# A change to a kernel

A Trainium2 kernel in Tile for eight cores. Each change is traced through the code before it is run; then its result is given, and at the end why.

## The inputs

From the reference program:

~~~python
D_MODEL = 1024
BATCH = 1
SEQ = 1024
DEPTH = 1
DEC_BATCH = 1
DEC_SEQ = 512
PAST_LEN = 128
GRID_W = 64
N_MEM = 256
EPS = 1e-6
POOL_GROUPS = 4
POOL_GROUP_DIM = D_MODEL // 8
POOL_WIDTH = POOL_GROUPS * POOL_GROUP_DIM
POOL_WINDOWS = (2, 4, 8, 16)
N_HEADS = 8
N_KV_HEADS = 2
HEAD_DIM = 64
ATTN_WIDTH = N_HEADS * HEAD_DIM
KV_WIDTH = N_KV_HEADS * HEAD_DIM
AXIS_DIM = HEAD_DIM // 2
ROPE_THETA = 10000.0
Q_BLOCK = 128
N_X_HEADS = 4
X_HEAD_DIM = D_MODEL // 8
X_WIDTH = N_X_HEADS * X_HEAD_DIM
N_BRANCH = 3
BRANCH_WIDTH = 512
IN_WIDTHS = (POOL_WIDTH, POOL_WIDTH, ATTN_WIDTH, KV_WIDTH, KV_WIDTH, ATTN_WIDTH, X_WIDTH, X_WIDTH, N_BRANCH * D_MODEL)
IN_DIM = 2 * POOL_WIDTH + 2 * ATTN_WIDTH + 2 * KV_WIDTH + 2 * X_WIDTH + N_BRANCH * D_MODEL
kernel_name = "hybrid_pool_gqa_xattn_gated_encoder"
_drawn_inputs = setup_float32
def setup_float32(seed: int = 0) -> dict:
    key = jax.random.key(0)
    ks = jax.random.split(key, 20)
    f32 = jnp.float32
    nrm = lambda k, shape, s: (jax.random.normal(k, shape, f32) * s).astype(f32)
    return {
        "x_prompt": nrm(ks[0], (BATCH, SEQ, D_MODEL), 1.0),
        "x_sample": nrm(ks[1], (DEC_BATCH, DEC_SEQ, D_MODEL), 1.0),
        "mem_prompt": nrm(ks[2], (BATCH, N_MEM, D_MODEL), 1.0),
        "mem_sample": nrm(ks[3], (DEC_BATCH, N_MEM, D_MODEL), 1.0),
        "ln_pre": 1.0 + nrm(ks[4], (D_MODEL,), 0.02),
        "ln_post": 1.0 + nrm(ks[5], (D_MODEL,), 0.02),
        "ln_mem": 1.0 + nrm(ks[6], (D_MODEL,), 0.02),
        "w_in": nrm(ks[7], (D_MODEL, IN_DIM), D_MODEL ** -0.5),
        "b_merge": nrm(ks[8], (N_BRANCH, D_MODEL), 0.01),
        "q_norm": 1.0 + nrm(ks[9], (HEAD_DIM,), 0.02),
        "k_norm": 1.0 + nrm(ks[10], (HEAD_DIM,), 0.02),
        "w_pool": nrm(ks[11], (POOL_GROUPS, POOL_GROUP_DIM, POOL_GROUP_DIM), POOL_GROUP_DIM ** -0.5),
        "pool_scale": 1.0 + nrm(ks[12], (POOL_WIDTH,), 0.1),
        "w_mem_kv": nrm(ks[13], (D_MODEL, 2 * X_WIDTH), D_MODEL ** -0.5),
        "w_branch": nrm(ks[14], (N_BRANCH, BRANCH_WIDTH, D_MODEL), BRANCH_WIDTH ** -0.5),
        "w_out": nrm(ks[15], (D_MODEL, D_MODEL), D_MODEL ** -0.5),
    }
def setup_float32(seed=0):
    import zlib
    import numpy as np
    out = dict(_drawn_inputs(seed))
    spreads = {}
    factors = {'ln_pre': 2.683,
     'ln_post': 10.634,
     'ln_mem': 8.0,
     'b_merge': 23.477,
     'q_norm': 8.0,
     'k_norm': 8.0}
    for name, (base, spread) in spreads.items():
        noise = np.random.default_rng([zlib.crc32(name.encode()), seed]).standard_normal(out[name].shape)
        drawn = base * np.exp(spread * noise) if base else spread * noise
        out[name] = __import__('jax').numpy.asarray(drawn.astype(out[name].dtype))
    for name, factor in factors.items():
        out[name] = (out[name] * factor).astype(out[name].dtype)
    return out
def setup_inputs():
    return {k: jnp.asarray(v).astype(jnp.bfloat16) for k, v in setup_float32(0).items()}
~~~

## The kernel

This version passes the check below.

~~~python
import numpy as np
import ml_dtypes
from concourse import bass, mybir
from concourse.libnrt import PhysicalAddress, get_dma_mask_from_physical, logical_to_physical_core_id
from concourse.kernels.custom_comms.operand import DstId, remote_transfer
F32, BF, FH = mybir.dt.float32, mybir.dt.bfloat16, mybir.dt.float16
ACT = mybir.ActivationFunctionType
ALU = mybir.AluOpType
AX = mybir.AxisListType
EPS = 1e-6
P = 128
NTAB = 640
POOL_W = (2, 4, 8, 16)
NB = 11
INFLIGHT = 3
FIRST = 2
def input_shard_spec():
    return {
        "x_prompt": (None, ("core_a", "core_b", "hbm"), None),
        "x_sample": (None, ("core_a", "core_b", "hbm"), None),
        "mem_prompt": (None, "hbm", None),
        "mem_sample": (None, "hbm", None),
    }
def _tables():
    tab = np.zeros((8, P, NTAB), np.float32)
    inv = 10000.0 ** (-np.arange(0, 32, 2, dtype=np.float64) / 32)
    cnt = np.zeros((8, P, 4, 192), np.float32)
    mask = np.ones((8, P, 2), np.float32)
    for r in range(8):
        row = np.concatenate([2 * r + np.arange(128) // 64, np.full(64, r)])
        col = np.concatenate([np.arange(128) % 64, np.arange(64)])
        ang = np.concatenate([row[:, None] * inv, col[:, None] * inv], axis=1)
        d = np.arange(P) % 64
        tab[r, :, 0:192] = np.cos(ang)[:, d // 2].T
        tab[r, :, 192:384] = np.sin(ang)[:, d // 2].T
        dd = np.arange(64)
        sgn = np.where(dd % 2 == 0, -1.0, 1.0)
        c = np.cos(ang)[:, dd // 2]
        s = np.sin(ang)[:, dd // 2] * sgn
        tab[r, :, 384:448] = c[:128]
        tab[r, :, 448:512] = s[:128]
        tab[r, :64, 512:576] = c[128:]
        tab[r, :64, 576:640] = s[128:]
        mask[r, :, 0] = r > 0
        mask[r, :, 1] = r < 7
        for g, w in enumerate(POOL_W):
            for base, n, L, o in ((r * 128, 128, 1024, 0), (r * 64, 64, 512, 128)):
                t = base + np.arange(n)
                lo = np.clip(t - w // 2, 0, L)
                hi = np.clip(t + (w - 1 - w // 2) + 1, 0, L)
                cnt[r, :, g, o:o + n] = 1.0 / (hi - lo)
    return tab.astype(np.float16), np.concatenate([cnt.reshape(8, P, 768), mask], 2).astype(np.float16)
def _consts():
    rot = np.zeros((P, P))
    for i in range(64):
        rot[2 * i + 1, 2 * i] = -1.0
        rot[2 * i, 2 * i + 1] = 1.0
    b = np.zeros((P, 2))
    b[:64, 0] = 1
    b[64:, 1] = 1
    half = np.concatenate([np.eye(P), rot], 1).astype(np.float16)
    bf = np.concatenate([np.eye(P), b], 1).astype(ml_dtypes.bfloat16)
    return np.concatenate([half.view(np.uint16), bf.view(np.uint16)], 1).view(np.float16)
def kernel(tc, ins, outs):
    from contextlib import ExitStack
    with ExitStack() as es:
        _body(tc, tc.nc, ins, outs, es)
def _send_to_zero(tc, tcc, sem, recv, src):
    for arm in tc.SwitchCoreId([mybir.EngineType.Pool], n=512):
        base = arm.logical - arm.logical % 8
        rank = arm.logical % 8
        phys = [logical_to_physical_core_id((base + r) % 128, arm.node_id_4, trn_type="TRN2") for r in range(8)]
        assert phys[rank] == arm.pa.phys
        pa = PhysicalAddress.from_phys(phys[0])
        masks = [get_dma_mask_from_physical(p, phys[0]) for p in phys]
        if rank == 0:
            tcc.wait_entry_barrier(synchronizes=[])
            tcc.wait_inc(sem, sum(bin(m).count("1") for m in masks[1:]), acquire=[recv])
        else:
            tcc.remote_dma(recv[:, rank, :], src, remote_sem=sem, pid=pa.pnc, routing_id=arm.pa.rid, dma_engine_mask=masks[rank])
def _body(tc, nc, ins, outs, es):
    V, S, G_, T, D = nc.vector, nc.scalar, nc.gpsimd, nc.tensor, nc.sync
    tabs, cnts = _tables()
    tab_d = nc.inline_tensor(tabs, name="tab_c")
    cnt_d = nc.inline_tensor(cnts, name="cnt_c")
    c16_d = nc.inline_tensor(_consts(), name="c16_c")
    ps_np = np.concatenate([np.tile(np.eye(64), (2, 2)), np.tile(np.eye(32), (4, 4))], 1).astype(np.float32)
    pair_d = nc.inline_tensor(ps_np, name="pair_c")
    pool = es.enter_context(tc.sbuf_pool(name="sb", bufs=1))
    ring = es.enter_context(tc.sbuf_pool(name="ring", bufs=NB))
    wk = es.enter_context(tc.sbuf_pool(name="wk", bufs=2))
    sm = es.enter_context(tc.sbuf_pool(name="sm", bufs=4))
    pz = es.enter_context(tc.psum_pool(name="pz", bufs=2))
    pS = es.enter_context(tc.psum_pool(name="pS", bufs=2))
    pT = es.enter_context(tc.psum_pool(name="pT", bufs=2))
    x_p, x_s = ins["x_prompt"], ins["x_sample"]
    w_in, w_mem, w_br, w_out = ins["w_in"], ins["w_mem_kv"], ins["w_branch"], ins["w_out"]
    xa = wk.tile([P, 1024], BF, tag="xin", name="xa")
    xb = wk.tile([P, 1024], BF, tag="xin", name="xb")[0:64, :]
    c16 = pool.tile([P, 386], FH, name="c16")
    tab = pool.tile([P, NTAB], FH, name="tab")
    vrow0 = pool.tile([8, P], BF, name="vrow0")
    vrow1 = pool.tile([9, P], BF, name="vrow1")
    vrow2 = pool.tile([28, P], BF, name="vrow2")
    gk = pool.tile([P, 64], BF, name="gk")
    wkv = pool.tile([P, 8, 256], BF, name="wkv")
    cnt = pool.tile([P, 770], FH, name="cnt")
    wp = pool.tile([P, 4, 128], BF, name="wp")
    groups = ((1, 0, 64), (0, 0, 64), (0, 64, 32), (0, 96, 32))
    lnps = {n: pool.tile([P, 8 * n], BF, name=f"lnps{n}") for n in (64, 32)}
    xres = [pool.tile([P, 8 * n], BF, name=f"xres{i}") for i, (_, _, n) in enumerate(groups)]
    pair = pool.tile([P, 2 * P], F32, name="pair")
    def row(ap):
        return ap.rearrange("(o p) -> o p", o=1)
    D.dma_start(out=xa[:], in_=x_p[0, :, :])
    D.dma_start(out=xb, in_=x_s[0, :, :])
    D.dma_start(out=c16[:], in_=c16_d[:, :])
    S.dma_start(out=vrow0[:], in_=ins["ln_pre"].rearrange("(o p) -> o p", p=P))
    S.preload_act_table(ACT.Exp)
    warm = pool.tile([P, 128], BF, name="warm")
    V.memset(warm[:], 0.0)
    wps = pz.tile([P, 128], F32, tag="z", name="wps")
    chunks = {}
    order = []
    def cols(src):
        v = src.rearrange("(k p) c -> p k c", p=P)
        return [(lambda t, h=h: t[:, :, h * 256:(h + 1) * 256], v[:, :, h * 256:(h + 1) * 256]) for h in range(2)]
    def win(c0):
        return cols(w_in[:, c0:c0 + 512])
    def rows(src):
        v = src.rearrange("(g p) c -> p g c", p=P)
        return [(lambda t, h=h: t[:, :, h * 512:(h + 1) * 512], v[:, :, h * 512:(h + 1) * 512]) for h in range(2)]
    state = {"next": 0}
    flow = []
    def paced(ins_):
        if len(flow) >= INFLIGHT:
            tc.add_manual_dep(ins_.ins, flow[-INFLIGHT].ins.name,
                              mybir.DependencyInfo(mybir.DependencyClass.Sync, mybir.DependencyReason.DATA), reason="bounded DMA queue")
        flow.append(ins_)
    def extra_loads(name):
        if name == "xg":
            D.dma_start(out=vrow2[0:24, :], in_=ins["b_merge"].rearrange("n (o p) -> (n o) p", p=P))
            D.dma_start(out=vrow2[24:28, :], in_=ins["pool_scale"].rearrange("(o p) -> o p", p=P))
            D.dma_start(out=cnt[:], in_=cnt_d[bass.ds(pid, 1), :, :].rearrange("o p c -> (o p) c"))
        elif name == "pg":
            D.dma_start(out=wp[:], in_=ins["w_pool"].rearrange("g c d -> c g d"))
        elif name in ("m1", "m2"):
            n = 64 if name == "m1" else 32
            D.dma_start(out=lnps[n][:], in_=ins["ln_post"].rearrange("(b c) -> b c", c=8 * n).unsqueeze(1).to_broadcast([P // n, n, 8 * n]))
        elif name in ("m3", "m4", "m5", "b0"):
            i = ("m3", "m4", "m5", "b0").index(name)
            o, t0, n = groups[i]
            D.dma_start(out=xres[i][:], in_=(x_p, x_s)[o][0, t0:t0 + n, :].rearrange("t (b c) -> b t c", c=8 * n))
        elif name == "b1":
            D.dma_start(out=pair[:], in_=pair_d[:, :])
    def load_mem():
        for t, cond, src in zip(mems, (pid % 4 < 2, pid % 4 > 1), ("mem_prompt", "mem_sample")):
            D.dma_start(out=t[:], in_=ins[src][0, :, :], cond=cond)
    def load_next():
        if state["next"] >= len(order):
            return
        name, srcs, shape = order[state["next"]]
        state["next"] += 1
        t = ring.tile(shape, BF, tag="w", name="w_" + name)
        for sl, src in srcs:
            paced(D.dma_start(out=sl(t), in_=src))
        chunks[name] = t
        extra_loads(name)
    wkv_src = w_in[:, 1536:1792].rearrange("(k p) c -> p k c", p=P)
    paced(D.dma_start(out=wkv[:], in_=wkv_src))
    z_shape, b_shape = [P, 8, 512], [P, 4, 1024]
    wq = chunks["q"] = ring.tile(z_shape, BF, tag="w", name="w_q")
    (sl, src), (sl1, src1) = win(1024)
    paced(D.dma_start(out=sl(wq), in_=src))
    D.dma_start(out=gk[:], in_=row(ins["k_norm"]).to_broadcast([P, 64]))
    pid = D.partition_id()
    ppid = G_.partition_id()
    D.dma_start(out=tab[:, 384:640], in_=tab_d[bass.ds(pid, 1), :, 384:640].rearrange("o p c -> (o p) c"))
    paced(D.dma_start(out=sl1(wq), in_=src1))
    D.dma_start(out=vrow1[8:9, :].rearrange("o (r d) -> o r d", r=2), in_=row(ins["q_norm"]).unsqueeze(1).to_broadcast([1, 2, 64]))
    D.dma_start(out=vrow1[0:8, :], in_=ins["ln_mem"].rearrange("(o p) -> o p", p=P))
    D.dma_start(out=tab[:, 0:384], in_=tab_d[bass.ds(pid, 1), :, 0:384].rearrange("o p c -> (o p) c"))
    order += [("ag", win(1792), z_shape), ("pi", win(0), z_shape)]
    order += [("mem", [(lambda t, h=h: t[:, :, h * 256:(h + 1) * 256],
                        w_mem[:, bass.ds((pid // 4) * 256 + h * 512, 256)].rearrange("(k p) c -> p k c", p=P)) for h in range(2)], z_shape)]
    order += [("xq", win(2304), z_shape), ("xg", win(2816), z_shape), ("pg", win(512), z_shape)]
    order += [(f"m{i}", win(3328 + 512 * i), z_shape) for i in range(6)]
    order += [("b0", rows(w_br[0]), b_shape)]
    order += [("b1", [(lambda t, h=h: t[h * 64:(h + 1) * 64], w_br[1, h * 256:(h + 1) * 256].rearrange("(g d) c -> d g c", d=64)) for h in range(2)], b_shape)]
    order += [("b2", rows(w_br[2]), b_shape)]
    order += [(f"o{i}", cols(w_out[:, 512 * i:512 * i + 512]), z_shape) for i in range(2)]
    load_next()
    ident = c16[:, 0:128]
    rot = c16[:, 128:256]
    identb = c16[:, 256:384].bitcast(BF)
    bones = c16[:, 384:386].bitcast(BF)
    mhalf = pool.tile([P, 16], F32, name="mhalf")
    G_.memset(mhalf[:], -0.5)
    mems = [pool.tile([P, 1024], BF, name=f"mem{i}") for i in range(2)]
    for t in mems:
        V.memset(t[:], 0.0)
    load_mem()
    for _ in range(NB - FIRST):
        load_next()
    with tc.manual_schedule(engines={mybir.EngineType.PE, mybir.EngineType.Activation, mybir.EngineType.DVE}):
        _stages(locals())
def _stages(env):
    (tc, nc, V, S, G_, T, D, ins, outs, pool, ring, wk, sm, pz, pS, pT, chunks, load_next, pid, ppid, mems, wkv, tab, gk, ident, identb,
     bones, mhalf, cnt, vrow0, vrow1, vrow2, wp, groups, lnps, xres, pair, rot, xa, xb, warm, wps) = (env[n] for n in (
        "tc nc V S G_ T D ins outs pool ring wk sm pz pS pT chunks load_next pid ppid mems wkv tab gk ident identb "
        "bones mhalf cnt vrow0 vrow1 vrow2 wp groups lnps xres pair rot xa xb warm wps").split())
    def warmup(n):
        for _ in range(n):
            T.matmul(wps[:], lhsT=warm[:], rhs=warm[:], start=True, stop=True)
    def rms_sum(x, n, nm, act=False):
        junk = wk.tile([P, 2, 512], BF, tag="junk", name="junk")
        ss = sm.tile([P, 2], F32, tag="ss", name="ss_" + nm)
        r = sm.tile([P, 1], F32, tag="rr", name="r_" + nm)
        S.activation(out=junk[0:n, 0, :], in_=x[:, 0:512], func=ACT.Square, scale=1.0 / 32, accum_out=ss[0:n, 0:1])
        if act:
            S.activation(out=junk[0:n, 1, :], in_=x[:, 512:1024], func=ACT.Square, scale=1.0 / 32, accum_out=ss[0:n, 1:2])
        else:
            V.scalar_tensor_tensor(out=junk[0:n, 1, :], in0=x[:, 512:1024], scalar=1.0 / 1024, in1=x[:, 512:1024], op0=ALU.mult, op1=ALU.mult, accum_out=ss[0:n, 1:2])
        return r, ss
    def rms_power(r, ss, n):
        V.scalar_tensor_tensor(out=r[0:n, :], in0=ss[0:n, 0:1], scalar=EPS, in1=ss[0:n, 1:2], op0=ALU.add, op1=ALU.add)
        return G_.tensor_tensor(out=r[0:n, :], in0=r[0:n, :], in1=mhalf[0:n, 0:1], op=ALU.pow)
    def rms_diag(r, n):
        dg = wk.tile([P, 128], FH, tag="dg", name="dg")
        V.tensor_scalar(out=dg[0:n, 0:n], in0=ident[0:n, 0:n], scalar1=r[0:n, 0:1], scalar2=None, op0=ALU.mult)
        return dg
    def turned(x, dg, n, b, ps):
        tp = ps.tile([P, 4, 128], F32, tag="T" if ps is pT else "z", name="xT")
        for k in range(4):
            T.matmul(tp[:, k, 0:n], lhsT=x[0:n, (4 * b + k) * 128:(4 * b + k + 1) * 128], rhs=dg[0:n, 0:n], start=True, stop=True)
        return tp
    def evac_dve(dst, tp, n, vecs, b):
        V.tensor_tensor(out=dst[:, 4 * b:4 * b + 4, :], in0=tp[:, :, 0:n], in1=vecs[:, 4 * b:4 * b + 4].unsqueeze(2).to_broadcast([P, 4, n]), op=ALU.mult)
    def evac_act(dst, tp, n, vecs, b):
        for k in range(4):
            S.activation(out=dst[:, 4 * b + k, :], in_=tp[:, k, 0:n], func=ACT.Copy, scale=vecs[:, 4 * b + k:4 * b + k + 1])
    hT = pool.tile([P, 8, 192], FH, name="hT")
    warmup(36)
    ra, ssa = rms_sum(xa[:], 128, "a")
    rms_power(ra, ssa, 128)
    rb, ssb = rms_sum(xb, 64, "b")
    rms_power(rb, ssb, 64)
    def columns(rows, n, ps):
        vps = ps.tile([P, 16], BF, tag="T" if ps is pT else "z", name="vps")
        T.transpose(vps[:, 0:n], rows[:], identb[0:n, 0:n])
        vec = pool.tile([P, n], F32, name=f"vec{n}")
        V.tensor_copy(out=vec[:], in_=vps[:, 0:n])
        return vec
    lnpre = columns(vrow0, 8, pT)
    warmup(4)
    dga = rms_diag(ra, 128)
    tpa = [turned(xa, dga, 128, b, pT) for b in range(2)]
    dgb = rms_diag(rb, 64)
    evac_dve(hT[:, :, 0:128], tpa[0], 128, lnpre, 0)
    evac_act(hT[:, :, 0:128], tpa[1], 128, lnpre, 1)
    warmup(6)
    tpb = [turned(xb, dgb, 64, b, pz) for b in range(2)]
    for b in range(2):
        evac_dve(hT[:, :, 128:192], tpb[b], 64, lnpre, b)
    send1 = pool.tile([P, 384], FH, name="send1")
    send2 = pool.tile([P, 632], FH, name="send2")
    ga1 = pool.tile([P, 8, 384], FH, name="ga1")
    ga2 = pool.tile([P, 8, 632], FH, name="ga2")
    def gather(dst, src):
        with tc.collective(replica_groups=[list(range(8))], shared_outs=[dst], sems=1) as cc:
            (recv,) = cc.sems
            cc.remote_dma_broadcast_einops(dst, src, remote_sem=recv, repeat="R p f -> S p R f")
            cc.wait_inc(recv, 16, acquire=[dst])
    def z_pair(w, sel, nm, N=192):
        ps = pz.tile([P, 2, N], F32, tag="z", name="z_" + nm)
        for j, c in enumerate(sel):
            for k in range(8):
                halves = c(k)
                m = P // len(halves)
                for i, lh in enumerate(halves):
                    T.matmul(ps[i * m:(i + 1) * m, j, :], lhsT=lh, rhs=hT[:, k, :], start=(k == 0), stop=(k == 7))
        return ps
    def natural(w, i):
        return lambda k: [w[:, k, i * 128:(i + 1) * 128]]
    def headpair(w, g):
        return lambda k: [w[:, k, (kv * 4 + g) * 64:(kv * 4 + g + 1) * 64] for kv in range(2)]
    kvA = pS.tile([P, 512], F32, tag="S", name="kvA")
    for k in range(8):
        T.matmul(kvA[:, 0:256], lhsT=hT[:, k, 0:128], rhs=wkv[:, k, :], start=(k == 0), stop=(k == 7))
    kvB = pS.tile([P, 512], F32, tag="S", name="kvB")
    for k in range(8):
        T.matmul(kvB[0:64, 0:192], lhsT=hT[:, k, 128:192], rhs=wkv[:, k, 0:192], start=(k == 0), stop=(k == 7))
        T.matmul(kvB[64:128, 128:192], lhsT=hT[:, k, 128:192], rhs=wkv[:, k, 192:256], start=(k == 0), stop=(k == 7))
    tabk = pool.tile([P, 4, 64], F32, name="tabk")
    gsw = gk[:].rearrange("p (i two) -> p i two", two=2)
    for j in range(4):
        src = tab[:, 384 + 64 * j:448 + 64 * j]
        if j % 2 == 0:
            G_.tensor_tensor(out=tabk[:, j, :], in0=src, in1=gk[:], op=ALU.mult)
        else:
            for e in range(2):
                G_.tensor_tensor(out=tabk[:, j, :].rearrange("p (i two) -> p i two", two=2)[:, :, e],
                                 in0=src.rearrange("p (i two) -> p i two", two=2)[:, :, e], in1=gsw[:, :, 1 - e], op=ALU.mult)
    kset = []
    for i, (ps, n, v0) in enumerate(((kvA, 128, 192), (kvB, 64, 320))):
        kc = wk.tile([P, 2, 64], F32, tag="kn", name="kc")
        V.tensor_copy(out=kc[0:n], in_=ps[0:n, 0:128].rearrange("p (h d) -> p h d", h=2))
        rk = wk.tile([P, 2], F32, tag="rk", name="rk")
        for h in range(2):
            junk = wk.tile([P, 64], BF, tag="junk64", name="junk64")
            S.activation(out=junk[0:n, :], in_=kc[0:n, h, :], func=ACT.Square, accum_out=rk[0:n, h:h + 1])
        vn = (128, 64)[i]
        S.activation(out=send1[:, v0:v0 + vn], in_=ps[:, 128:128 + vn], func=ACT.Copy)
        t1 = wk.tile([P, 2, 64], F32, tag="kt1", name="kt1")
        t2 = wk.tile([P, 2, 64], F32, tag="kt2", name="kt2")
        V.tensor_tensor(out=t1[0:n], in0=kc[0:n], in1=tabk[0:n, 2 * i, :].unsqueeze(1).to_broadcast([n, 2, 64]), op=ALU.mult)
        kv_ = kc[0:n].rearrange("p h (i two) -> p h i two", two=2)
        t2v = t2[0:n].rearrange("p h (i two) -> p h i two", two=2)
        s2v = tabk[0:n, 2 * i + 1, :].rearrange("p (i two) -> p i two", two=2)
        V.tensor_tensor(out=t2v[:, :, :, 0], in0=kv_[:, :, :, 1], in1=s2v[:, :, 0].unsqueeze(1).to_broadcast([n, 2, 32]), op=ALU.mult)
        V.tensor_scalar(out=rk[0:n, :], in0=rk[0:n, :], scalar1=1.0 / 64, scalar2=EPS, op0=ALU.mult, op1=ALU.add)
        G_.tensor_tensor(out=rk[0:n, :], in0=rk[0:n, :], in1=mhalf[0:n, 0:2], op=ALU.pow)
        V.tensor_tensor(out=t2v[:, :, :, 1], in0=kv_[:, :, :, 0], in1=s2v[:, :, 1].unsqueeze(1).to_broadcast([n, 2, 32]), op=ALU.mult)
        V.tensor_tensor(out=t1[0:n], in0=t1[0:n], in1=t2[0:n], op=ALU.add)
        kset.append((t1, rk, n))
    cosT, sinT = tab[:, 0:192], tab[:, 192:384]
    seg = ((0, 128), (128, 64))
    qT = [pool.tile([P, 4, n], FH, name=f"qT{n}") for _, n in seg]
    sq = [pool.tile([P, 4, n], BF, name=f"sq{n}") for _, n in seg]
    w = chunks["q"]
    qps, qrs, qt1s = [], [], []
    for gp in range(2):
        ps = z_pair(w, [headpair(w, 2 * gp), headpair(w, 2 * gp + 1)], "q")
        for (o, n), d in zip(seg, sq):
            S.activation(out=d[:, 2 * gp:2 * gp + 2, :], in_=ps[:, :, o:o + n], func=ACT.Square)
        qr = wk.tile([P, 2, 192], FH, tag="qr", name="qr")
        S.activation(out=qr[:], in_=ps[:], func=ACT.Copy)
        qps.append(ps)
        qrs.append(qr)
        if gp == 0:
            vec = columns(vrow1, 9, pT)
            lnmem, gq = vec[:, 0:8], vec[:, 8:9]
            rotg = pool.tile([P, P], FH, name="rotg")
            V.tensor_scalar(out=rotg[:], in0=rot, scalar1=gq, scalar2=None, op0=ALU.mult)
    load_next()
    def q_cos(gp):
        t1 = wk.tile([P, 2, 192], F32, tag="qt1", name="qt1")
        V.scalar_tensor_tensor(out=t1[:], in0=qps[gp][:], scalar=gq, in1=cosT.unsqueeze(1).to_broadcast([P, 2, 192]), op0=ALU.mult, op1=ALU.mult)
        qt1s.append(t1)
    def q_rot(gp):
        rp = pT.tile([P, 2, 192], F32, tag="T", name="rp")
        T.matmul(rp[:].rearrange("p a t -> p (a t)"), lhsT=rotg[:], rhs=qrs[gp][:].rearrange("p a t -> p (a t)"), start=True, stop=True)
        t2 = wk.tile([P, 2, 192], F32, tag="qt2", name="qt2")
        V.tensor_tensor(out=t2[:], in0=rp[:], in1=sinT.unsqueeze(1).to_broadcast([P, 2, 192]), op=ALU.mult)
        for (o, n), d in zip(seg, qT):
            G_.tensor_tensor(out=d[:, 2 * gp:2 * gp + 2, :], in0=qt1s[gp][:, :, o:o + n], in1=t2[:, :, o:o + n], op=ALU.add)
    krs = []
    for t1, rk, n in kset:
        kr = wk.tile([P, 128], FH, tag="kr", name="kr")
        for h in range(2):
            V.tensor_scalar(out=kr[0:n, h * 64:h * 64 + 64], in0=t1[0:n, h, :], scalar1=rk[0:n, h:h + 1], scalar2=None, op0=ALU.mult)
        krs.append(kr)
    q_cos(0)
    for i, (kr, n, col0) in enumerate(((krs[0], 128, 0), (krs[1], 64, 128))):
        kp = pT.tile([P, 128], FH, tag="T", name="kp")
        T.transpose(kp[:, 0:n], kr[0:n, :], ident[0:n, 0:n])
        V.tensor_copy(out=send1[:, col0:col0 + n], in_=kp[:, 0:n])
    gather(ga1[:], send1[:])
    q_cos(1)
    V.tensor_tensor(out=mems[0][:], in0=mems[0][:], in1=mems[1][:], op=ALU.add)
    def gate_half(name, sel, gt, gp):
        w = chunks[name]
        ps = z_pair(w, [sel(w, 2 * gp), sel(w, 2 * gp + 1)], name)
        th = wk.tile([P, 2, 192], F32, tag="th", name="th")
        S.activation(out=th[:], in_=ps[:], func=ACT.Tanh, scale=0.5)
        if gp == 1:
            load_next()
        return lambda: V.scalar_tensor_tensor(out=gt[:, 2 * gp:2 * gp + 2, :], in0=th[:], scalar=1.0, in1=ps[:], op0=ALU.add, op1=ALU.mult)
    g1 = pool.tile([P, 4, 192], BF, name="gate_ag")
    stt0 = gate_half("ag", headpair, g1, 0)
    q_rot(0)
    q_rot(1)
    rm, ssm = rms_sum(mems[0][:], 128, "m", act=True)
    stt0()
    rqp = pS.tile([P, 16], F32, tag="S", name="rqp")
    for g in range(4):
        T.matmul(rqp[:, 2 * g:2 * g + 2], lhsT=sq[0][:, g, :], rhs=bones, start=True, stop=True)
    for gp in range(2):
        T.matmul(rqp[:, 8 + 2 * gp:10 + 2 * gp], lhsT=sq[1][:, 2 * gp:2 * gp + 2, :].rearrange("p g t -> p (g t)"), rhs=bones, start=True, stop=True)
    rq = pool.tile([P, 12], F32, name="rq")
    V.tensor_scalar(out=rq[:], in0=rqp[:, 0:12], scalar1=1.0, scalar2=64 * EPS, op0=ALU.mult, op1=ALU.add)
    mpow = rms_power(rm, ssm, 128)
    for c in range(3):
        rp_ = G_.tensor_tensor(out=rq[:, 4 * c:4 * c + 4], in0=rq[:, 4 * c:4 * c + 4], in1=mhalf[:, 0:4], op=ALU.pow)
        tc.add_manual_dep(rp_.ins, mpow.ins.name, mybir.DependencyInfo(mybir.DependencyClass.NoSync, mybir.DependencyReason.DATA), reason="memory norm first")
    gate_half("ag", headpair, g1, 1)()
    dgm = rms_diag(rm, 128)
    memT = pool.tile([P, 8, 128], FH, name="memT")
    U = pool.tile([P, 4, 222], F32, name="U")
    mixed = pool.tile([P, 4, 192], BF, name="mixed")
    w = chunks["pi"]
    edge = send2[:, 512:632].rearrange("p (g t) -> p g t", g=4)
    for gp in range(2):
        gs = slice(2 * gp, 2 * gp + 2)
        ps = z_pair(w, [natural(w, 2 * gp), natural(w, 2 * gp + 1)], "pi")
        S.activation(out=U[:, gs, 8:136], in_=ps[:, :, 0:128], func=ACT.Copy)
        S.activation(out=U[:, gs, 151:215], in_=ps[:, :, 128:192], func=ACT.Copy)
        for c, b, n in ((0, 8, 7), (7, 128, 8), (15, 151, 7), (22, 207, 8)):
            G_.tensor_copy(out=edge[:, gs, c:c + n], in_=U[:, gs, b:b + n])
        if gp == 0:
            tpm = [turned(mems[0], dgm, 128, h, pT) for h in range(2)]
            evac_dve(memT[:], tpm[0], 128, lnmem, 0)
            evac_act(memT[:], tpm[1], 128, lnmem, 1)
    load_next()
    def mem_k():
        mkp = pz.tile([P, 2, 128], F32, tag="z", name="mkp")
        wm = chunks["mem"]
        for h in range(2):
            for k in range(8):
                T.matmul(mkp[:, h, :], lhsT=wm[:, k, h * 128:(h + 1) * 128], rhs=memT[:, k, :], start=(k == 0), stop=(k == 7))
        S.activation(out=send2[:, 0:256], in_=mkp[:].rearrange("p h t -> p (h t)"), func=ACT.Copy)
        return nothing
    def mem_v():
        mvp = pz.tile([P, 256], F32, tag="z", name="mvp")
        wm = chunks["mem"]
        for k in range(8):
            T.matmul(mvp[:], lhsT=memT[:, k, :], rhs=wm[:, k, 256:512], start=(k == 0), stop=(k == 7))
        V.tensor_copy(out=send2[:, 256:512], in_=mvp[:])
        load_next()
        gather(ga2[:], send2[:])
        pool_mix()
        return nothing
    br = [pool.tile([P, 4, 192], BF, name=f"br{n}") for n in range(3)]
    bhalf = pool.tile([P, 24], F32, name="bhalf")
    pscale = pool.tile([P, 4], F32, name="pscale")
    def merge_vectors():
        v2ps = pT.tile([P, 28], BF, tag="T", name="v2ps")
        T.transpose(v2ps[:], vrow2[:], identb[0:28, 0:28])
        V.tensor_scalar(out=bhalf[:], in0=v2ps[:, 0:24], scalar1=0.5, scalar2=None, op0=ALU.mult)
        V.tensor_copy(out=pscale[:], in_=v2ps[:, 24:28])
    def pool_mix():
        left, right = (ppid + 7) % 8, (ppid + 1) % 8
        for o, n, c, slot, m in ((0, 8, 7, left, 0), (136, 7, 0, right, 1), (143, 8, 22, left, 0), (215, 7, 15, right, 1)):
            hv = ga2[:, bass.ds(slot, 1), 512:632].rearrange("p o (g t) -> p (o g) t", g=4)
            G_.tensor_tensor(out=U[:, :, o:o + n], in0=hv[:, :, c:c + n], in1=cnt[:, 768 + m:769 + m].unsqueeze(2).to_broadcast([P, 4, n]), op=ALU.mult)
        cur = U
        for g, wd in enumerate(POOL_W):
            sh = wd // 2
            nxt = wk.tile([P, 888], F32, tag="dbl", name=f"dbl{g}")[:, 0:(4 - g) * 222].rearrange("p (g t) -> p g t", t=222)
            ln = 222 - (wd - 1)
            lo = 0 if g == 0 else 1
            G_.tensor_tensor(out=nxt[:, :, 0:ln], in0=cur[:, lo:, 0:ln], in1=cur[:, lo:, sh:sh + ln], op=ALU.add)
            for base, n, o in ((8, 128, 0), (151, 64, 128)):
                pl = wk.tile([P, 128], F32, tag="pl", name="pl")
                G_.tensor_tensor(out=pl[:, 0:n], in0=nxt[:, 0, base - sh:base - sh + n], in1=cnt[:, g * 192 + o:g * 192 + o + n], op=ALU.mult)
                G_.tensor_tensor(out=mixed[:, g, o:o + n], in0=pl[:, 0:n], in1=U[:, g, base:base + n], op=ALU.subtract)
            cur = nxt
    hsl = [slice(kv * 64, (kv + 1) * 64) for kv in range(2)]
    XS = 128 ** -0.5
    class Part:
        def __init__(self, sp, nseg, seglen, scales, act):
            self.sp, self.nseg, self.len, self.scales, self.act = sp, nseg, seglen, scales, act
        def top(self):
            n = self.nseg
            nmax = sm.tile([P, 4], F32, tag="nmax", name="nmax")
            V.tensor_reduce(out=nmax[:, 0:n], in_=self.sp, axis=AX.X, op=ALU.max, negate=True)
            self.bias = sm.tile([P, 4], F32, tag="bias", name="bias")
            if isinstance(self.scales, float):
                V.tensor_scalar(out=self.bias[:, 0:n], in0=nmax[:, 0:n], scalar1=self.scales, scalar2=None, op0=ALU.mult)
            else:
                V.tensor_tensor(out=self.bias[:, 0:n], in0=nmax[:, 0:n], in1=self.scales, op=ALU.mult)
        def exp(self):
            self.p = wk.tile([P, self.nseg, self.len], FH, tag="p", name="p")
            self.l = sm.tile([P, 4], F32, tag="l", name="l")
            for i in range(self.nseg):
                S.activation(out=self.p[:, i, :], in_=self.sp[:, i, :], func=ACT.Exp, bias=self.bias[:, i:i + 1],
                             scale=self.scales if isinstance(self.scales, float) else self.scales[:, i:i + 1], accum_out=self.l[:, i:i + 1])
        def norm(self):
            n = self.nseg
            V.reciprocal(out=self.l[:, 0:n], in_=self.l[:, 0:n])
            for i in range(n):
                V.tensor_scalar(out=self.p[:, i, :], in0=self.p[:, i, :], scalar1=self.l[:, i:i + 1], scalar2=None, op0=ALU.mult)
        def turn(self, shape, moves):
            self.tp = pT.tile([P] + shape, FH, tag="T", name="tp")
            for dst, src in moves(self.tp, self.p):
                T.transpose(dst, src, ident)
            self.pt = wk.tile([P] + shape, FH, tag="pt", name="pt")
        def evac(self):
            if self.act:
                S.activation(out=self.pt[:], in_=self.tp[:], func=ACT.Copy)
            else:
                V.tensor_copy(out=self.pt[:], in_=self.tp[:])
    class Prompt:
        def __init__(self, g):
            self.g = g
        def scores(self):
            g = self.g
            sps = [pS.tile([P, 1, 1024], F32, tag="S", name="sp") for _ in range(2)]
            for hf in range(2):
                for kv in range(2):
                    T.matmul(sps[kv][:, 0, hf * 512:(hf + 1) * 512], lhsT=qT[0][hsl[kv], g, :], rhs=ga1[hsl[kv], 4 * hf:4 * hf + 4, 0:128], start=True, stop=True)
            self.parts = [Part(sps[kv][:], 1, 1024, rq[:, 2 * g + kv:2 * g + kv + 1], kv == 1) for kv in range(2)]
        def turn(self, i):
            self.parts[i].turn([8, 128], lambda tp, p: [(tp[:, r, :], p[:, 0, r * 128:(r + 1) * 128]) for r in range(8)])
        def values(self):
            self.o = pT.tile([P, 128], F32, tag="T", name="oacc")
            for r in range(8):
                for kv in range(2):
                    T.matmul(self.o[hsl[kv], :], lhsT=ga1[:, r, 192 + kv * 64:256 + kv * 64], rhs=self.parts[kv].pt[:, r, :], start=(r == 0), stop=(r == 7))
        def gated(self):
            V.tensor_tensor(out=br[1][:, self.g, 0:128], in0=self.o[:], in1=g1[:, self.g, 0:128], op=ALU.mult)
    class Sample:
        def __init__(self, gp):
            self.gp = gp
        def scores(self):
            gp = self.gp
            sp = pS.tile([P, 2, 512], F32, tag="S", name="sps")
            for kv in range(2):
                T.matmul(sp[:, kv, :], lhsT=qT[1][hsl[kv], 2 * gp:2 * gp + 2, :].rearrange("p g t -> p (g t)"), rhs=ga1[hsl[kv], :, 128:192], start=True, stop=True)
            self.parts = [Part(sp[:], 2, 512, rq[:, 8 + 2 * gp:10 + 2 * gp], False)]
        def turn(self, i):
            self.parts[0].turn([8, 128], lambda tp, p: [(tp[hsl[kv], r, :], p[:, kv, r * 64:(r + 1) * 64]) for r in range(8) for kv in range(2)])
        def values(self):
            self.o = pS.tile([P, 2, 512], F32, tag="S", name="oas")
            for r in range(8):
                for kv in range(2):
                    T.matmul(self.o[hsl[kv], kv, 0:128], lhsT=ga1[hsl[kv], r, 320:384], rhs=self.parts[0].pt[hsl[kv], r, :], start=(r == 0), stop=(r == 7))
        def gated(self):
            gs = slice(2 * self.gp, 2 * self.gp + 2)
            for kv in range(2):
                V.tensor_tensor(out=br[1][hsl[kv], gs, 128:192], in0=self.o[hsl[kv], kv, 0:128].rearrange("p (a t) -> p a t", a=2), in1=g1[hsl[kv], gs, 128:192], op=ALU.mult)
    class CrossPrompt:
        def scores(self):
            sp = pS.tile([P, 4, 256], F32, tag="S", name="xsp")
            for h in range(4):
                f, hh = h // 2, h % 2
                T.matmul(sp[:, h, :], lhsT=xqT[:, h, 0:128], rhs=ga2[:, 4 * f:4 * f + 2, hh * 128:(hh + 1) * 128], start=True, stop=True)
            self.parts = [Part(sp[:], 4, 256, XS, True)]
        def turn(self, i):
            self.parts[0].turn([8, 128], lambda tp, p: [(tp[:, 2 * h + m, :], p[:, h, m * 128:(m + 1) * 128]) for h in range(4) for m in range(2)])
        def values(self):
            self.o = pT.tile([P, 4, 128], F32, tag="T", name="oax")
            for h in range(4):
                f, hh = h // 2, h % 2
                for m in range(2):
                    T.matmul(self.o[:, h, :], lhsT=ga2[:, 4 * f + m, 256 + hh * 128:384 + hh * 128], rhs=self.parts[0].pt[:, 2 * h + m, :], start=(m == 0), stop=(m == 1))
        def gated(self):
            V.tensor_tensor(out=br[2][:, :, 0:128], in0=self.o[:], in1=g2[:, :, 0:128], op=ALU.mult)
    class CrossSample:
        def scores(self):
            sp = pS.tile([P, 2, 256], F32, tag="S", name="xss")
            for f in range(2):
                for hh in range(2):
                    T.matmul(sp[hsl[hh], f, :], lhsT=xqT[:, 2 * f + hh, 128:192], rhs=ga2[:, 4 * f + 2:4 * f + 4, hh * 128:(hh + 1) * 128], start=True, stop=True)
            self.parts = [Part(sp[:], 2, 256, XS, False)]
        def turn(self, i):
            self.parts[0].turn([2, 2, 128], lambda tp, p: [(tp[:, f, m, :], p[:, f, m * 128:(m + 1) * 128]) for f in range(2) for m in range(2)])
        def values(self):
            self.o = pT.tile([P, 4, 64], F32, tag="T", name="oaxs")
            for f in range(2):
                for hh in range(2):
                    for m in range(2):
                        T.matmul(self.o[:, 2 * f + hh, :], lhsT=ga2[:, 4 * f + 2 + m, 256 + hh * 128:384 + hh * 128],
                                 rhs=self.parts[0].pt[:, f, m, hh * 64:(hh + 1) * 64], start=(m == 0), stop=(m == 1))
        def gated(self):
            V.tensor_tensor(out=br[2][:, :, 128:192], in0=self.o[:], in1=g2[:, :, 128:192], op=ALU.mult)
    g0 = pool.tile([P, 4, 192], BF, name="gate_pg")
    g2 = pool.tile([P, 4, 192], BF, name="gate_xg")
    xqT = pool.tile([P, 4, 192], FH, name="xqT")
    tm = pool.tile([P, 24, 192], FH, name="tm")
    def nothing():
        pass
    def xq_half(gp):
        w = chunks["xq"]
        ps = z_pair(w, [natural(w, 2 * gp), natural(w, 2 * gp + 1)], "xq")
        S.activation(out=xqT[:, 2 * gp:2 * gp + 2, :], in_=ps[:], func=ACT.Copy)
        if gp == 1:
            load_next()
        return nothing
    def merge_half(i, gp):
        w = chunks[f"m{i}"]
        ps = z_pair(w, [natural(w, 2 * gp), natural(w, 2 * gp + 1)], "m")
        for j in range(2):
            f = 4 * i + 2 * gp + j
            S.activation(out=tm[:, f, :], in_=ps[:, j, :], func=ACT.Tanh, bias=bhalf[:, f:f + 1], scale=0.5)
        if gp == 1:
            load_next()
        return nothing
    def pool_half(gp):
        ps = pT.tile([P, 2, 192], F32, tag="T", name="z_wp")
        for j in range(2):
            T.matmul(ps[:, j, :], lhsT=wp[:, 2 * gp + j, :], rhs=mixed[:, 2 * gp + j, :], start=True, stop=True)
        for j in range(2):
            g = 2 * gp + j
            V.scalar_tensor_tensor(out=br[0][:, g, :], in0=ps[:, j, :], scalar=pscale[:, g:g + 1], in1=g0[:, g, :], op0=ALU.mult, op1=ALU.mult)
    accs, mTs = {}, {}
    def branch(i, t0, n, parts=1, between=None, pool_product=False, defer=False, pending=()):
        ts = slice(t0, t0 + 64)
        w = chunks[f"b{n}"]
        no = 8 // parts
        if n == 0:
            accs[i] = wk.tile([P, 8, 64], BF, tag="acc", name="acc")
        elif n == 2:
            mTs[i] = pool.tile([P, 8, 64], BF, name=f"mT{i}")
        acc = accs[i]
        sums = []
        for h in range(parts):
            if h == 0:
                ps = pz.tile([P, no, 64], F32, tag="z", name="z_b")
            else:
                ps = pS.tile([P, no, 64], F32, tag="S", name="z_b")
            os = slice(h * no, (h + 1) * no)
            for o in range(no):
                if between and o == 6:
                    between()
                for k in range(4):
                    T.matmul(ps[:, o, :], lhsT=w[:, k, (h * no + o) * 128:(h * no + o + 1) * 128], rhs=br[n][:, k, ts], start=(k == 0), stop=(k == 3))
            gate = tm[:, n * 8 + h * no:n * 8 + (h + 1) * no, ts]
            dst = acc[:, os] if n == 0 else wk.tile([P, no, 64], BF, tag="gb" if n == 2 else "pt", name="gb")[:]
            if pool_product:
                S.activation(out=dst, in_=ps[:], func=ACT.Copy)
                up = wk.tile([P, no, 64], BF, tag="p", name="up")
                G_.tensor_scalar(out=up[:], in0=gate, scalar1=1.0, scalar2=None, op0=ALU.add)
                G_.tensor_tensor(out=dst, in0=up[:], in1=dst, op=ALU.mult)
            else:
                V.scalar_tensor_tensor(out=dst, in0=gate, scalar=1.0, in1=ps[:], op0=ALU.add, op1=ALU.mult)
            for f in pending:
                f()
            pending = ()
            if n > 0:
                total = lambda os=os, dst=dst: V.tensor_tensor(out=(acc if n == 1 else mTs[i])[:, os], in0=acc[:, os], in1=dst, op=ALU.add)
                if defer:
                    sums.append(total)
                else:
                    total()
        return sums
    units = [Prompt(g) for g in range(4)] + [Sample(0), Sample(1), CrossPrompt(), CrossSample()]
    halves = [lambda h=h: xq_half(h) for h in range(2)]
    halves += [lambda h=h: gate_half("xg", natural, g2, h) for h in range(2)]
    halves += [lambda h=h: gate_half("pg", natural, g0, h) for h in range(2)]
    halves += [lambda i=i, h=h: merge_half(i, h) for i in range(6) for h in range(2)]
    first, second, rest = [], [], halves[:]
    for a, b in ((0, 2), (1, 1), (1, 1), (2, 1), (2, 1), (2, 1), (1, 1), (1, 0)):
        first.append([rest.pop(0) for _ in range(a)])
        second.append([rest.pop(0) for _ in range(b)])
    first[0] = [mem_k, mem_v]
    second[7] = [lambda: branch(0, 128, 0)]
    prev = None
    for step, u in enumerate(units):
        u.scores()
        for part in u.parts:
            part.top()
        if step == 0:
            first[0].pop(0)()
            u.parts[0].exp()
            first[0].pop(0)()
        else:
            u.parts[0].exp()
            first[step].pop(0)()()
        u.parts[0].norm()
        if len(u.parts) > 1:
            u.parts[1].exp()
        post = first[step][0]() if first[step] else nothing
        if prev is not None:
            prev.values()
            prev.gated()
        if len(u.parts) > 1:
            u.parts[1].norm()
        post()
        posts = [z() for z in second[step]]
        if step == 2:
            merge_vectors()
        if step in (4, 5):
            pool_half(step - 4)
        for i, part in enumerate(u.parts):
            u.turn(i)
            part.evac()
        for post in posts:
            if post:
                post()
        prev = u
    assert not rest
    recv = [ring.tile([P, 8, 512], BF, tag="w", name=f"recv{i}")[:] for i in range(2)]
    last = ring.tile([P, 2, 8, 256], BF, tag="w", name="recv2")
    recv += [last[:, 0], last[:, 1]]
    class Output:
        def __init__(self, i):
            self.i = i
            self.o, self.t0, self.n = groups[i]
            self.c = 8 * self.n
        def project(self, ks):
            n, c = self.n, self.c
            if ks[0] == 0:
                self.ps = pS.tile([P, 512], F32, tag="S", name="psY")[:, 0:c]
            off = self.t0 % 64
            for k in ks:
                for b in range(P // n):
                    w = chunks[f"o{b * c // 512}"]
                    T.matmul(self.ps[b * n:(b + 1) * n, :], lhsT=mTs[min(self.i, 2)][:, k, off:off + n], rhs=w[:, k, b * c % 512:b * c % 512 + c], start=(k == 0), stop=(k == 7))
        def squares(self):
            self.ss = sm.tile([P, 1], F32, tag="fss", name="fss")
            junk = wk.tile([P, 2, 512], BF, tag="junk", name="junkf")
            S.activation(out=junk[:, 0, 0:self.c], in_=self.ps, func=ACT.Square, accum_out=self.ss[:])
        def scale(self):
            self.t = wk.tile([P, 888], F32, tag="dbl", name="ft")[:, 0:self.c]
            V.tensor_tensor(out=self.t, in0=self.ps, in1=lnps[self.n][:], op=ALU.mult)
        def total(self):
            pp = pT.tile([P, 1], F32, tag="T", name="pp")
            T.matmul(pp[:], lhsT=pair[:, (0 if self.n == 64 else P):][:, 0:P], rhs=self.ss[:], start=True, stop=True)
            self.r = sm.tile([P, 1], F32, tag="fr", name="fr")
            S.activation(out=self.r[:], in_=pp[:], func=ACT.Sqrt, scale=1.0 / 1024, bias=eps[:])
        def send(self):
            i = self.i
            y = recv[i][:, 0, :]
            V.reciprocal(out=self.r[:], in_=self.r[:])
            V.scalar_tensor_tensor(out=y, in0=self.t, scalar=self.r[:, 0:1], in1=xres[i][:], op0=ALU.mult, op1=ALU.add)
            _send_to_zero(tc, cc, cc.sems[i], recv[i], y)
        def store(self, eng, p, blocks=None):
            per = (128, 64)[self.o]
            v = outs[self.o][0].rearrange("(r t) (b c) -> b t r c", t=per, c=self.c)[:, self.t0:self.t0 + self.n]
            for b in blocks or range(P // self.n):
                eng.dma_start(out=v[b], in_=recv[self.i][b * self.n:(b + 1) * self.n], cond=(p == 0))
    ALL = list(range(8))
    eps = sm.tile([P, 1], F32, tag="feps", name="eps")
    G_.memset(eps[:], 16 * EPS)
    S.preload_act_table(ACT.Sqrt)
    spid = S.partition_id()
    with tc.collective(replica_groups=[list(range(8))], shared_outs=[recv[0], recv[1], last[:]], sems=4, stream="out") as cc:
        out = [Output(i) for i in range(4)]
        branch(1, 0, 0)
        units[-1].values()
        units[-1].gated()
        branch(0, 128, 1)
        branch(0, 128, 2)
        branch(1, 0, 1)
        branch(1, 0, 2)
        out[0].project(ALL)
        out[0].squares()
        out[0].scale()
        out[1].project(ALL[:4])
        out[0].total()
        out[1].project(ALL[4:])
        out[0].send()
        out[0].store(D, pid)
        out[1].squares()
        out[1].scale()
        branch(2, 64, 0, between=out[1].total, pool_product=True)
        out[1].send()
        out[1].store(D, pid)
        sums = branch(2, 64, 1, defer=True)
        branch(2, 64, 2, 2, pending=sums)
        out[2].project(ALL)
        out[2].squares()
        out[2].scale()
        out[3].project(ALL[:5])
        out[2].total()
        out[3].project(ALL[5:])
        out[2].send()
        out[3].squares()
        out[3].total()
        out[3].scale()
        out[3].send()
        out[2].store(S, spid)
        out[3].store(D, pid)
~~~

## The check

Each version is built for the chip and then run in the instruction-level simulator with its race detector on. The run must end, and the outputs must be finite and agree with the reference within bounds. A version can fail by a data race, a semaphore race, a deadlock, NaN or inf, wrong values, a read of memory that it has not written, or a refusal by the build. The simulator fills memory that was never written with NaN and refuses most reads of bytes that still belong to an earlier tile. Tile gives a tile its slot at its first write; tiles of one tag take their slots in the order in which the code first writes them, while other ready work may be reordered; a deadlock over slots is found when the kernel is built.

## Change 1, to the kernel above

~~~diff
--- before.py
+++ after.py
@@ -120,7 +120,7 @@
     warm = pool.tile([P, 128], BF, name="warm")
     V.memset(warm[:], 0.0)
     wps = pz.tile([P, 128], F32, tag="z", name="wps")
-    chunks = {}
+    chunks, last_dma = {}, {}
     order = []
     def cols(src):
         v = src.rearrange("(k p) c -> p k c", p=P)
@@ -165,6 +165,7 @@
         for sl, src in srcs:
             paced(D.dma_start(out=sl(t), in_=src))
         chunks[name] = t
+        last_dma[name] = flow[-1]
         extra_loads(name)
     wkv_src = w_in[:, 1536:1792].rearrange("(k p) c -> p k c", p=P)
     paced(D.dma_start(out=wkv[:], in_=wkv_src))
@@ -205,9 +206,9 @@
     with tc.manual_schedule(engines={mybir.EngineType.PE, mybir.EngineType.Activation, mybir.EngineType.DVE}):
         _stages(locals())
 def _stages(env):
-    (tc, nc, V, S, G_, T, D, ins, outs, pool, ring, wk, sm, pz, pS, pT, chunks, load_next, pid, ppid, mems, wkv, tab, gk, ident, identb,
+    (tc, nc, V, S, G_, T, D, ins, outs, pool, ring, wk, sm, pz, pS, pT, chunks, load_next, pid, ppid, mems, last_dma, wkv, tab, gk, ident, identb,
      bones, mhalf, cnt, vrow0, vrow1, vrow2, wp, groups, lnps, xres, pair, rot, xa, xb, warm, wps) = (env[n] for n in (
-        "tc nc V S G_ T D ins outs pool ring wk sm pz pS pT chunks load_next pid ppid mems wkv tab gk ident identb "
+        "tc nc V S G_ T D ins outs pool ring wk sm pz pS pT chunks load_next pid ppid mems last_dma wkv tab gk ident identb "
         "bones mhalf cnt vrow0 vrow1 vrow2 wp groups lnps xres pair rot xa xb warm wps").split())
     def warmup(n):
         for _ in range(n):
@@ -406,12 +407,14 @@
         S.activation(out=U[:, gs, 8:136], in_=ps[:, :, 0:128], func=ACT.Copy)
         S.activation(out=U[:, gs, 151:215], in_=ps[:, :, 128:192], func=ACT.Copy)
         for c, b, n in ((0, 8, 7), (7, 128, 8), (15, 151, 7), (22, 207, 8)):
-            G_.tensor_copy(out=edge[:, gs, c:c + n], in_=U[:, gs, b:b + n])
+            copied = G_.tensor_copy(out=edge[:, gs, c:c + n], in_=U[:, gs, b:b + n])
         if gp == 0:
             tpm = [turned(mems[0], dgm, 128, h, pT) for h in range(2)]
             evac_dve(memT[:], tpm[0], 128, lnmem, 0)
             evac_act(memT[:], tpm[1], 128, lnmem, 1)
     load_next()
+    tc.add_manual_dep(copied.ins, last_dma["xg"].ins.name,
+                      mybir.DependencyInfo(mybir.DependencyClass.Sync, mybir.DependencyReason.DATA), reason="weights first")
     def mem_k():
         mkp = pz.tile([P, 2, 128], F32, tag="z", name="mkp")
         wm = chunks["mem"]
@@ -640,7 +643,7 @@
     halves += [lambda h=h: gate_half("pg", natural, g0, h) for h in range(2)]
     halves += [lambda i=i, h=h: merge_half(i, h) for i in range(6) for h in range(2)]
     first, second, rest = [], [], halves[:]
-    for a, b in ((0, 2), (1, 1), (1, 1), (2, 1), (2, 1), (2, 1), (1, 1), (1, 0)):
+    for a, b in ((0, 2), (2, 1), (2, 1), (2, 1), (1, 1), (1, 1), (1, 1), (1, 0)):
         first.append([rest.pop(0) for _ in range(a)])
         second.append([rest.pop(0) for _ in range(b)])
     first[0] = [mem_k, mem_v]
@@ -648,6 +651,8 @@
     prev = None
     for step, u in enumerate(units):
         u.scores()
+        if step == 2:
+            merge_vectors()
         for part in u.parts:
             part.top()
         if step == 0:
@@ -668,8 +673,6 @@
             u.parts[1].norm()
         post()
         posts = [z() for z in second[step]]
-        if step == 2:
-            merge_vectors()
         if step in (4, 5):
             pool_half(step - 4)
         for i, part in enumerate(u.parts):
~~~

### Trace

1. Hunks in order.
 - `chunks, last_dma = {}, {}` adds a host-side dict; no memory is involved.
 - `last_dma[name] = flow[-1]` records the last paced weight DMA of each chunk that `load_next()` loads.
 - `_stages` unpacks `last_dma`, added in the tuple and in the name string.
 - The edge copies bind `copied`, and a Sync dependency is added from `copied` to the last `xg` DMA. Engines: Pool and the SP queue; memory: `send2`, `U`, ring slot of `xg`.
 - The table of (a, b) pairs changes. It moves `pg` and `m` halves across steps and the second `xg` half forward within step 1, touching tags `z`, `th`, `w`.
 - `merge_vectors()` moves from after `posts` in step 2 to just after `u.scores()`. It touches tag `T`, `vrow2`, `bhalf`, `pscale`.

2. Names. The target tuple reads `... ppid, mems, last_dma, wkv ...` and the string reads `... ppid mems last_dma wkv ...`, the same position. `locals()` in `_body` contains `last_dma`, because it is a variable of `_body` bound at the top. `copied` is bound in the loop before its use. No name fails.

3. Does `last_dma["xg"]` exist when the dependency is made? `order` starts ag, pi, mem, xq, xg. One `load_next()` loads ag. The loop `for _ in range(NB - FIRST)` runs 9 times: pi, mem, xq, xg, pg, m0, m1, m2, m3. So xg is loaded before `_stages`. `paced` appends each DMA to `flow`, and the record precedes `extra_loads(name)`, whose DMAs are not paced anyway. `flow[-1]` is therefore the second half of xg, and the `.ins.name` form is that of `paced`.

4. Direction of the edge. In `paced`, the first argument is the new DMA and the second is the name of the older one, so the first waits for the second. Here `copied.ins` is first, so the Pool copy waits for the xg load. The xg DMA is older in program order, so the edge points backward as it should.

5. Can the xg DMA itself wait on Pool's copy? Ring tiles written before it: q, ag, pi, mem, xq, making xg the sixth of 11 slots, so it needs no release. Its paced predecessors are the second half of mem and the two halves of xq, chaining back to `wkv` and q, all with fresh slots. Other SP work before it: input and constant loads, and `load_mem()`, which needs only `V.memset(t[:], 0.0)`. None reads anything Pool writes. Later refills (m4 onward) wait for PE to finish q, ag, pi, but their tiles come after xg in the first-write order of tag `w`. No cycle arises.

6. Does the delay on Pool close a loop further on? `copied` is the last copy of the gp = 1 trip, columns 22 to 29 of `edge`. What needs it is `gather(ga2[:], send2[:])`. That gather is consumed by `pool_mix` and the cross units (steps 6, 7). PE, ACT and DVE go on through steps 0 to 3 with `ga1`. A remote core waits longer for ga2, but each core's xg load completes on its own. Finite delay only.

7. Counts of the new table. Column a: 0+2+2+2+1+1+1+1 = 10. Column b: 2+1+1+1+1+1+1+0 = 8. Halves: 2+2+2+12 = 18. `assert not rest` holds. By hand:
 - step 0: second xq0, xq1
 - step 1: first xg0, xg1; second pg0
 - step 2: first pg1, m0.0; second m0.1
 - step 3: first m1.0, m1.1; second m2.0
 - step 4: m2.1; m3.0
 - step 5: m3.1; m4.0
 - step 6: m4.1; m5.0
 - step 7: m5.1, then the replaced `second[7]`, branch 0.

 Every step from 1 on has an item for `first[step].pop(0)()()`.

8. Is `bhalf` read before it is written? m0.0 now runs in step 2 as `post = first[step][0]()`. The moved call sits after `u.scores()`, hence ahead of it in the code, and `V.tensor_scalar(out=bhalf[:] ...` precedes the Tanh with `bias=bhalf[:, f:f + 1]`. With the old placement this would have been a read of unwritten bytes; the move supplies the value in time. `vrow2` comes from two DMAs issued right after xg, already queued.

9. Tag T order around the move. Step 1 writes oacc0, tp0, tp1; step 2 writes v2ps, oacc1, tp, tp. With two slots, v2ps needs tp0's release, which is DVE's evac in step 1, before DVE reaches `bhalf`. oacc1 needs tp1's slot (ACT evac, step 1) and precedes the next tp, which needs v2ps read: both DVE reads come before `top` in step 2. PE runs scores, v2ps, pg1, m0.0, values. Nothing there waits on a later instruction of DVE or ACT.

10. Tag z in step 1, where two gate halves now stand back to back. PE: scores, xg0, xg1, values of unit 0, pg0, turns. xg0's readers are ACT's Tanh and the product that `()()` issues at once. xg1 waits on xq1's copy, done in step 0. xg1's product is deferred to `post()`, after `norm`; pg0 takes xg0's slot, so it need not wait for `post()`. pg0's product comes after evac; step 2's pg1 needs xg1's slot, freed at `post()`, and m0.0 needs pg0's slot, freed at the end of step 1. The rotation never waits on something that itself stands behind the waiter.

11. Tag `th`, two slots: xg0, xg1, pg0, pg1, as before the change. ACT's Tanh for pg0 needs xg0's product, issued before `norm` of part 0. ACT order: exp0, Tanh xg0, exp1, Tanh xg1, Tanh pg0, evac. exp1 needs DVE's `top`, which is earlier. pg1's Tanh in step 2 needs `post()` of step 1. Clean.

12. Step 3: m1.0, m1.1, then values, then m2.0. m1.0 takes m0.0's slot, m1.1 takes m0.1's, m2.0 takes m1.0's, whose only readers are ACT's Tanh behind exp0. ACT exp1 needs `top`. Single-part units at steps 4 to 7 have an empty second `first` entry, so `post = nothing`.

13. Refills and consumers. `load_next()` order is unchanged: m4, m5, b0, b1, b2, then o0 after xg1 and o1 after pg1. They reuse slots q, ag, pi, mem, xq, xg, pg in release order. m4 is needed at step 5 and its slot, q, was freed before step 0. `recv` tiles take slots of m0 to m2, released by step 4. `g0` is complete at step 2's end, before `pool_half` at steps 4 and 5; `g2` before its use at step 7; `pscale` before step 4. `tm` features 0 to 7 (m0, m1) are done by step 3, before branch 0.

14. PSUM collisions and operands: v2ps and every moved tile are tile-tracked, each in its own bank, and the PSUM page's rule on two engines in one bank is met by those dependencies. No new operand kind appears; Pool's copy still works from SBUF to SBUF.

15. Weighing: no fault was found. The riskiest new access is m0.0's read of `bhalf` in step 2, closed by `merge_vectors()` right after `u.scores()`. The riskiest new wait is Pool on xg, closed by xg's fresh ring slot and SP work free of Pool. The remaining doubt is the builder's handling of a dependency added late. The forecast is a pass.

Verdict before the run: it passes the check (chance of passing: 90 in 100).

### Result

The version passed the check.

## Why change 1 passed

A near version read memory that it had not written, or went out of bounds:

~~~text
concourse.bass_interp.WorkerFailure: Worker process crashed during simulation: 1 (exit code 1), 2 (exit code 1), 3 (exit code 1), 4 (exit code 1), 5 (exit code 1), 6 (exit code 1), 7 (exit code 1), 8 (exit code 1)
Worker 1 raised RuntimeError: Attempt to read data for sbuf tensor bhalf_657 (id: 97) accessed memory that's uninitialized
(The other workers' errors are in this exception's `raised`, and on stderr.)
~~~

From that version to this one:

~~~diff
--- before.py
+++ after.py
@@ -652,4 +652,6 @@
     for step, u in enumerate(units):
         u.scores()
+        if step == 2:
+            merge_vectors()
         for part in u.parts:
             part.top()
@@ -672,6 +674,4 @@
         post()
         posts = [z() for z in second[step]]
-        if step == 2:
-            merge_vectors()
         if step in (4, 5):
             pool_half(step - 4)
~~~

The place most easily broken is the first merge half. The new pairs `(0, 2), (2, 1), (2, 1), ...` give step 2 two early halves, `pg` half 1 and `m0` half 0. The second runs as `post = first[step][0]()` and its Tanh reads `bias=bhalf[:, f:f + 1]`. `bhalf` is written only in `merge_vectors()`, so that call has to stand earlier in the code. It does: `if step == 2: merge_vectors()` follows `u.scores()`.

The near version differs only in that placement: the call came after `posts = [z() for z in second[step]]`, behind both `m0` halves. Its message names `bhalf_657` as "uninitialized", which is exactly that read. In the kernel before the change the late call was safe, since its pairs put `pg` in step 2 and `m0` only in step 3.

The moved transpose also keeps tag `T` turning: it takes the slot that step 1's DVE evacuation frees, and DVE reads it before `top`. The rule, that a read like this one needs an earlier write in the code, comes from the code and the message. Correctness on a chip: not run.

The trace in hindsight. Step 8 decided it, and the near version's run confirms its claim about the old placement. One step has a false detail. Step 5 says "Its paced predecessors are the second half of mem and the two halves of xq". With `flow[-INFLIGHT]` and three in flight, the first half of `xg` waits for the second half of `mem`, and the second half of `xg` for the first half of `xq`; the second half of `xq` is no paced predecessor. No cycle follows either way. The recounts agree: 10 and 8 make 18 halves, and 9 loads follow the first. The pass settles step 15's doubt about a dependency added late, for build and simulator.

To carry over. When a schedule table moves work to an earlier step, list the small vectors that the moved work reads and check that the code writing each one still comes first.
